# A change to a kernel

A Trainium2 kernel in raw Bass. Each change is traced through the code before it is run; then its result is given, and at the end why.

## The inputs

From the reference program:

~~~python
D_MODEL = 1024
BATCH = 1
SEQ = 1024
DEPTH = 2
GRID_W = 64
CTX_LEN = 256
D_MIX = 1024
HEAD_DIM = 64
EPS = 1e-6
A_GROUPS = 4
A_WIDTH = A_GROUPS * HEAD_DIM
CHUNK = 128
B_HEADS = 8
B_KV_HEADS = 2
B_GROUP = B_HEADS // B_KV_HEADS
B_WIDTH = B_HEADS * HEAD_DIM
B_KV_WIDTH = B_KV_HEADS * HEAD_DIM
Q_BLOCK = 128
ATTN_SCALE = HEAD_DIM ** -0.5
ROPE_THETA = 10000.0
HALF_ROT = HEAD_DIM // 2
ROPE_FREQS = HALF_ROT // 2
C_HEADS = 4
C_WIDTH = C_HEADS * HEAD_DIM
M_CHUNK = 128
F_BIAS_LO = 3.0
F_BIAS_HI = 6.0
SPLIT_SIZES = (A_WIDTH, A_WIDTH, A_WIDTH,
               B_WIDTH, B_KV_WIDTH, B_KV_WIDTH, B_WIDTH,
               C_WIDTH, C_WIDTH, C_WIDTH, C_WIDTH, C_WIDTH, 4 * C_HEADS)
D_IN = 3 * A_WIDTH + 2 * B_WIDTH + 2 * B_KV_WIDTH + 5 * C_WIDTH + 4 * C_HEADS
DEPTH_2 = 1
GLA_HEADS = 4
GLA_DK = 128
GLA_DV = 256
GLA_RANK = 16
GLA_TAU = 16.0
GLA_CHUNK = 64
GLA_QK = GLA_HEADS * GLA_DK
GLA_V = GLA_HEADS * GLA_DV
RET_HEADS = 4
RET_DK = 128
RET_DV = 256
def setup_inputs(seed=0):
    out = dict(first_inputs(seed))
    for name, value in second_inputs(seed + 1).items():
        if name != "x":
            out[name + "_2"] = value
    return out
def setup_inputs(seed=0):
    import zlib
    import numpy as np
    out = dict(_drawn_inputs(seed))
    spreads = {}
    factors = {'b_s': 8.0,
     'g_q': 8.0,
     'g_k': 8.0,
     'g_head': 5.52,
     'b_router_group_2': 3.547,
     'b_router_expert_2': 3.763}
    for name, (base, spread) in spreads.items():
        noise = np.random.default_rng([zlib.crc32(name.encode()), seed]).standard_normal(out[name].shape)
        drawn = base * np.exp(spread * noise) if base else spread * noise
        out[name] = __import__('jax').numpy.asarray(drawn.astype(out[name].dtype))
    for name, factor in factors.items():
        out[name] = (out[name] * factor).astype(out[name].dtype)
    return out
~~~

## The kernel

This version passes the check below. Parts that the changes do not touch are left out, as marked.

~~~python
from contextlib import ExitStack
import numpy as np
import concourse.bass as bass
from concourse import mybir
F32 = mybir.dt.float32
I32 = mybir.dt.int32
U32 = mybir.dt.uint32
ALU = mybir.AluOpType
ACT = mybir.ActivationFunctionType
AX = mybir.AxisListType.X
NC_T = 2
NL_T = 8
NT = NC_T + NL_T
T = NT * 128
ARENA = 53200
# ... lines 16 to 24 left out
        self.sem, self.step, self.n, self.at, self.counted = sem, step, 0, {}, False
    def by(self, *key):
        self.n += self.step
        assert self.at.setdefault(key, self.n) == self.n, key
        return self.sem, self.step
    def of(self, *key):
        return self.sem, (self.at[key] if self.counted else self.at.get(key, 1))
# ... lines 32 to 38 left out
    def seq(self, e, ins):
        self.n += 1
        ins.then_inc(self.sem, 1)
        e.wait_ge(self.sem, self.n)
# ... lines 43 to 51 left out
def bc(ap, n):
    return ap.unsqueeze(len(ap.shape)).broadcast_to(list(ap.shape) + [n])
def mid(ap, n):
    p, m = ap.shape
    return ap.unsqueeze(1).broadcast_to([p, n, m])
# ... lines 57 to 59 left out
        ins = e.matmul(out, l, r, start=(i == 0), stop=(i == n - 1))
# ... lines 61 to 63 left out
        ins = e.transpose(o, i, idn)
# ... lines 65 to 71 left out
        self.arena, self.at = arena, 0
# ... lines 73 to 87 left out
    before = None
# ... lines 89 to 92 left out
        before = u
    next(before, None)
    next(before, None)
def program(nc, I, out):
    with ExitStack() as ctx:
        arena = ctx.enter_context(nc.sbuf_tensor("arena", [128, ARENA], F32))
# ... lines 99 to 106 left out
        def signal(name, step=1):
# ... lines 108 to 116 left out
        P = [psum[:, i, :] for i in range(8)]
# ... lines 118 to 123 left out
        vo, ao, go = own("vector_step"), own("scalar_step"), own("gpsimd_step")
        met = {n: signal(n + "_met") for n in ("pe", "v", "a", "g")}
        def meet(e, who, stage):
            e.drain().then_inc(*met[who].by(stage))
            for n in met:
                if n != who:
                    e.wait_ge(*met[n].of(stage))
# ... lines 131 to 133 left out
        al = Arena(arena)
# ... lines 135 to 168 left out
        acop, aexp, arst = signal("a_copied"), signal("a_exponentials"), signal("a_rstd")
        vsta, vcop, vmul = signal("v_statistics"), signal("v_copied"), signal("v_products")
        gmul = signal("g_products")
# ... lines 172 to 213 left out
        def a_setup(e):
            e.wait_ge(*cv_in.of(1))
            e.wait_ge(*vmul.of("eps"))
            for i in range(2):
                if i:
                    e.wait_ge(*vmul.of("silu", 0))
                e.activation(ctmp, cvec[:, i], ACT.Exp, scale=-1.0).then_inc(*aexp.by("silu", i))
# ... lines 221 to 258 left out
        def v_ada_mod(e, n, g, bank):
            dst = (MODs[0], MODs[1], MOD2)[n]
            e.wait_ge(*turned.of("ada", n, g))
            d_ = dst[:, 4 * g:4 * g + 4, :]
            vo.seq(e, e.tensor_reduce(d_, bank.rearrange("p (a j x) -> p a x j", a=4, j=4)[:, :, 0:2, :], AX, ALU.add))
            e.tensor_tensor(d_, d_, bc(badd[n][:, 4 * g:4 * g + 4], 2), ALU.add).then_inc(*vmul.by("ada", n, g))
        al.at = top
# ... lines 266 to 302 left out
        def v_am(e, l):
# ... lines 304 to 306 left out
            e.tensor_tensor(AM, AM, bc(gns[:, l, :], 2), ALU.mult).then_inc(*vmul.by("am", l))
        def mod_of(l):
            return (MODs[0], MODs[1], MOD2)[l]
        def a_norm_out(e, l, t, b):
# ... lines 311 to 313 left out
            for j in range(4):
                ins = e.activation(xT[:, j, tile(t)], b[:, tile(j)], ACT.Identity,
                                   bias=mod_of(l)[:, j, v:v + 1], scale=AM[:, j, v:v + 1])
# ... lines 317 to 350 left out
        al.at = keep
# ... lines 352 to 392 left out
        def pe_gm(e, l):
            if l == 0:
                pe_gm_tile(e, l, 0)
            for p in range(NT // 2 + 1):
# ... lines 397 to 405 left out
                if p:
                    if p == 1:
                        e.wait_ge(*stage_in.of("gm", l))
                    for t in gm_pair(l, p - 1):
                        x_ = vu[:, t % 4, :]
# ... lines 411 to 464 left out
        def v_gm_tile(e, l, t):
            x_ = vu[:, t % 4, :]
# ... lines 467 to 476 left out
            e.tensor_tensor(t1, t1, x_, ALU.mult).then_inc(*vmul.by("gmarg", l, t))
# ... lines 478 to 498 left out
            e.tensor_reduce(st[:, 4:8], q4, AX, ALU.add).then_inc(*vsta.by("gm", l, t))
            yield
            e.wait_ge(*arst.of("gm", l, t))
            e.tensor_tensor(v4, v4, bc(st[:, 4:8], 64), ALU.mult).then_inc(*vmul.by("gmn", l, t))
# ... lines 503 to 534 left out
        al.at = keep
# ... lines 536 to 543 left out
        def qk_parts(t, kind):
            n = 2 if kind == "k" else 8
            x_ = KV[:, t, 0:128] if kind == "k" else qs[:, t % 4, :]
            y_, z_, st = t1b[:, t % 2, 0:64 * n], t2b[:, t % 2, 0:64 * n], stb[:, t % 2, 0:n]
# ... lines 548 to 581 left out
        def a_qk(e, l):
            def norm(t, kind):
                n, x_, y_, z_, st = qk_parts(t, kind)
# ... lines 585 to 617 left out
        def g_qk(e, l):
            def part(t, kind):
                n, x_, y_, z_, st = qk_parts(t, kind)
# ... lines 621 to 624 left out
                e.tensor_tensor(y_, x_, x_, ALU.mult).then_inc(*gmul.by("sq", l, t, kind))
# ... lines 626 to 642 left out
        def v_qk(e, l):
            e.wait_ge(*qk_in.of("qk", l))
            def part(t, kind):
                n, x_, y_, z_, st = qk_parts(t, kind)
# ... lines 647 to 649 left out
                e.tensor_reduce(st, y3, AX, ALU.add).then_inc(*vsta.by("qk", l, t, kind))
# ... lines 651 to 719 left out
        al.at = mark
# ... lines 721 to 753 left out
        def pe_att(e, l):
# ... lines 755 to 788 left out
            for u in range(len(units) + 3):
                if u < len(units):
# ... lines 791 to 794 left out
                    for r, a_, b_ in score_parts(l, u):
# ... lines 796 to 799 left out
                        if (r, b_) in ((0, T), (0, n - 256), (1, 256), (1, T)) or n < T:
                            ins.then_inc(*prod.by("scores", l, u, r, b_))
# ... lines 802 to 824 left out
        def v_att(e, l):
            units, last = att_units(l), None
            for u in range(len(units) + 3):
# ... lines 828 to 853 left out
                if x >= 0:
# ... lines 855 to 862 left out
                    e.tensor_reduce(att2, y4.rearrange("p r k d -> p r d k"), AX, ALU.add).then_inc(*vmul.by("att", l, x))
# ... lines 864 to 871 left out
        def a_att(e, l):
            units = att_units(l)
            for u in range(len(units) + 2):
# ... lines 875 to 879 left out
                if u < len(units):
                    n, st = att_tiles(l, u) * 128, sts[:, u % 6, :]
                    if u > 1:
                        e.wait_ge(*turned.of("P", l, u - 2, att_tiles(l, u - 2) // 2 - 1))
                    for r in (1, 0):
                        e.wait_ge(*vsta.of("att", l, u, r))
                        e.activation(Pm[:, u % 2, r * n:(r + 1) * n], att_scores(l, u, r), ACT.Exp, bias=st[:, 2 + r:3 + r],
                                     scale=0.125, accum_out=st[:, 4 + r:5 + r]).then_inc(*aexp.by("att", l, u, r))
# ... lines 888 to 899 left out
        al.at = keep
# ... lines 901 to 911 left out
        al.at = chunk_end
# ... lines 913 to 918 left out
        al.at = top
# ... lines 920 to 1024 left out
        def a_ml(e, l):
# ... lines 1026 to 1041 left out
            for p, t in enumerate(ML4):
# ... lines 1043 to 1047 left out
                if p == 0:
# ... lines 1049 to 1051 left out
                    e.activation(B, B, ACT.Ln, bias=1.0).then_inc(*aexp.by("soft", l))
# ... lines 1053 to 1079 left out
        def v_gate_rows(e, l):
# ... lines 1081 to 1100 left out
            e.tensor_tensor(NM, B, M, ALU.subtract).then_inc(*vsta.by("nm", l))
            e.wait_ge(*vsta.of("nm", l))
        def v_gate_ends(e, l):
            e.wait_ge(*gmul.of("stack", l))
            for d in range(2):
# ... lines 1106 to 1115 left out
                ins = e.tensor_tensor(by_chunk(stack[64 + 32 * d:68 + 32 * d, :]), by_chunk(Wd[r, :]),
                                      bc(frm[:, :, 0 if d else 127], 128), ALU.add)
            ins.then_inc(*vsta.by("stack", l))
            e.wait_ge(*vsta.of("stack", l))
            for d in range(2):
                r = rows4(d)
                ends = by_chunk(stack[r, :])[:, :, 0 if d else 127]
                ins = e.tensor_tensor(dx[r], bc(ends, 4), mid(ident[r, 32 * d:32 * d + 4], NT), ALU.mult)
# ... lines 1124 to 1143 left out
        def a_gate_cols(e, l):
# ... lines 1145 to 1152 left out
            for d in range(2):
                e.activation(colM[:, :, d, :], m3[:, :, 32 * d:32 * d + 4], ACT.Exp, scale=-1.0)
# ... lines 1155 to 1160 left out
        def g_kw(e, l, q):
# ... lines 1162 to 1167 left out
            e.tensor_tensor(kw[:, q % 4, :].rearrange("p (a h n) -> p a h n", a=2, h=2),
                            kc(c).rearrange("p a (h n) -> p a h n", h=2),
                            bc(colA[:, c, 2 + d, :].rearrange("p (a h) -> p a h", a=2), 64), ALU.mult
# ... lines 1171 to 1188 left out
        def v_inc(e, l, q):
# ... lines 1190 to 1194 left out
            for j in range(2):
                js = slice(65 * j, 65 * j + 65)
# ... lines 1197 to 1206 left out
        def g_arg(e, l, n):
            for d in range(2):
# ... lines 1209 to 1211 left out
                e.tensor_tensor(a3, a3, mid(mneg[:, d, :], 4), ALU.add).then_inc(*gmul.by("arg", l, d, n))
        def a_arg(e, l, n):
            c = tiles_of(l)[n]
            for d in range(2):
# ... lines 1216 to 1218 left out
                for h in range(4):
                    ins = e.activation(Dm[:, d, tile(h)], NMb[:, d, tile(h)], ACT.Exp, bias=colW[:, c, d, h:h + 1])
# ... lines 1221 to 1254 left out
        def v_scores(e, l, n):
# ... lines 1256 to 1259 left out
            for d in range(2):
                s = psum[:, 6:8, 260:390] if d else psum[:, 2:4, 256:386]
                ins = e.tensor_tensor(nd[:, d, :].rearrange("p (j r n) -> p r j n", j=2, r=2),
                                      s.rearrange("p r (j n) -> p r j n", j=2),
                                      bc(colA[:, c, d, :].rearrange("p (j r) -> p r j", r=2), 65), ALU.mult)
# ... lines 1265 to 1270 left out
        def v_heads(e, l, n):
            c, s_ = tiles_of(l)[n], scst[:, n % 2, 0:8]
# ... lines 1273 to 1278 left out
            vo.seq(e, e.scalar_tensor_tensor(s_, n8[:, :, 64], -1.0, n8[:, :, 64], ALU.mult, ALU.max))
            vo.seq(e, e.tensor_tensor(s_, s_, colM[:, c].rearrange("p d h -> p (d h)"), ALU.max))
            vo.seq(e, e.reciprocal(s_, s_))
            vo.seq(e, e.tensor_tensor(n8[:, :, 0:64], n8[:, :, 0:64], bc(s_, 64), ALU.mult))
# ... lines 1283 to 1286 left out
        def v_head_norm(e, l, n):
            e.wait_ge(*gmul.of("sq", l, n))
            e.tensor_reduce(scst[:, n % 2, 8:12], sqb.rearrange("p (h n) -> p h n", h=4), AX, ALU.add
# ... lines 1290 to 1293 left out
        def g_heads(e, l, n):
# ... lines 1295 to 1301 left out
            go.seq(e, e.tensor_tensor(H3, H3, bc(scst[:, n % 2, 8:12], 64), ALU.mult))
            go.seq(e, e.tensor_tensor(h_, h_, gh, ALU.mult))
# ... lines 1304 to 1343 left out
        def v_gate_diag(e, l, n):
# ... lines 1345 to 1348 left out
            for q in range(2):
# ... lines 1350 to 1352 left out
                e.tensor_tensor(dg[:, q], mid(ident, 4), bc(cols, 128), ALU.mult).then_inc(*vsta.by("gate_row", l, n, q))
# ... lines 1354 to 1483 left out
        def a_out(e, l):
# ... lines 1485 to 1491 left out
            def stats(key, t, src, s_):
# ... lines 1493 to 1495 left out
                e.activation(sqo, src, ACT.Square, accum_out=s_).then_inc(*arst.by(key + "s", l, t))
            def root(key, t, s_):
                e.wait_ge(*arst.of(key + "s", l, t))
                a_inv_root(e, s_, 1024).then_inc(*arst.by(key, l, t))
# ... lines 1500 to 1612 left out
        al.at = top
        xnT_2 = al(8, T)
        mask_at = al.at - 1024
        lmask, AF = al(8, 128), al(8)
        work = al.at
        OT, Yc = al(8, 1024), al(8, 1024)
        ret_work = al.at
# ... lines 1620 to 1622 left out
        al.at = work
        BF, BB, VT, KT, QT = [0, 0], [0, 0], [0, 0], [0, 0], [0, 0]
# ... lines 1625 to 1628 left out
        E, KF, KDF, KDB = al(T), al(2, 128), al(2, 128), al(2, 128)
# ... lines 1630 to 1655 left out
        def due(g, slots, after=0):
            return [(h, i) for h in range(4) for i, s in enumerate(slots) if SLOTS * h + s + after == g]
        def due_next(g, slots, after=0):
            first, later = slots
# ... lines 1660 to 1675 left out
        def sp_gla_const(e):
            sp_gg_weights(e, 0)
            e.wait_ge(*turned.of("norm", 2, 0, 1))
            e.dma_start(lmask, I["k_lmask"]).then_inc(*stage_in.by("lmask"))
# ... lines 1680 to 1702 left out
        LR_COLS = [slice(128 * NC_T, 128 * NC_T + 512), slice(0, 128 * NC_T), slice(128 * NC_T + 512, T)]
# ... lines 1704 to 1723 left out
        def pe_gla_z(e, h, i):
            d, n = divmod(i, 3)
            a_, b_ = COLS3[n]
# ... lines 1727 to 1734 left out
            e.matmul(z_bank(h, i)[:, 0:b_ - a_], WLR[:, d, :], LRT[:, a_:b_], start=True, stop=True).then_inc(*proj.by("z", h, i))
        def a_gla_z(e, h, i):
# ... lines 1737 to 1739 left out
            e.activation((BF, BB)[d][h % 2][:, a0:a1], z_bank(h, i)[:, 0:a1 - a0], ACT.Identity, bias=bz[:, 4 * d + h:4 * d + h + 1]
                         ).then_inc(*acop.by("z", h, i))
        def a_gla_soft(e, h, i):
            d, n = divmod(i, 3)
            if n == 0:
# ... lines 1745 to 1749 left out
                ao.seq(e, e.activation(E, (BF, BB)[d][h % 2], ACT.Abs))
            elif n == 1:
                ao.seq(e, e.activation(E, E, ACT.Exp, scale=-1.0))
            else:
                e.activation(E, E, ACT.Ln, bias=1.0).then_inc(*aexp.by("soft", h, d))
        def v_gla_decay(e, h, i):
            d, n = divmod(i, 3)
            b_ = (BF, BB)[d][h % 2]
            if n == 0:
                e.wait_ge(*aexp.of("soft", h, d))
                vo.seq(e, e.tensor_scalar(b_, b_, 0.0, 0.0625, ALU.min, ALU.mult))
                vo.seq(e, e.scalar_tensor_tensor(E, E, -0.0625, b_, ALU.mult, ALU.add))
                return
            for c in range(5 * n - 5, 5 * n):
                v_, e_ = b_[:, tile(c)], E[:, tile(c)]
                if d:
                    v_, e_ = v_[:, ::-1], e_[:, ::-1]
                ins = e.tensor_tensor_scan(v_, ones, e_, 0.0, ALU.mult, ALU.add)
# ... lines 1768 to 1773 left out
        def a_gla_end(e, h, i):
            b_, order = BB[h % 2], back_order()
            if i == 0:
                a_gla_dec(e, h, 1)
            for n in range(5 * i, min(5 * i + 5, NT - 1)):
                c = order[n]
                ins = e.activation(E[:, tile(c)], b_[:, tile(c)], ACT.Exp, scale=-1.0, bias=b_[:, 128 * c:128 * c + 1])
# ... lines 1781 to 1817 left out
        def a_gla_tile(e, h, f):
# ... lines 1819 to 1826 left out
            if t >= NC_T:
                ins = e.activation(tmb[:, f % 2, 0:128], b[:, 0:128], ACT.Copy, scale=float(128 ** -0.5))
# ... lines 1829 to 1871 left out
        def a_gla_forth_end(e, h, c):
            b_ = BF[h % 2]
# ... lines 1874 to 1879 left out
            e.activation(KF[:, c % 2, :], b_[:, tile(c)], ACT.Exp, scale=-1.0, bias=b_[:, 128 * c + 127:128 * c + 128]
# ... lines 1881 to 1928 left out
        def v_gla_differences(e, h, hf, n):
            f4, b4, q4, k4, rf, rb_ = gla_level(h, hf, n)
            qk_free(e, h, hf, n)
            e.tensor_tensor(q4[:, :, 1, :], f4[:, :, 1, :], rf, ALU.subtract)
            e.tensor_tensor(k4[:, :, 0, :], rf, f4[:, :, 0, :], ALU.subtract).then_inc(*vsta.by("level", h, hf, n))
        def g_gla_differences(e, h, hf, n):
# ... lines 1935 to 1937 left out
            e.tensor_tensor(q4[:, :, 0, :], b4[:, :, 0, :], rb_, ALU.subtract)
            e.tensor_tensor(k4[:, :, 1, :], rb_, b4[:, :, 1, :], ALU.subtract).then_inc(*gmul.by("level_arg", h, hf, n))
# ... lines 1940 to 1973 left out
        def v_gla_scores(e, h, s):
            hf, n = s // 8, s % 8 - 1
            ac3 = gla_half(h, hf)[4]
            if n < 0:
                e.wait_ge(*prod.of("diagonal", h, hf))
                if not (h or hf):
                    e.wait_ge(*stage_in.of("lmask"))
                e.tensor_tensor(ac3, P[0].rearrange("p (c t) -> p c t", c=4),
                                lmask[:, 7, :].unsqueeze(1).broadcast_to([128, 4, 128]), ALU.mult
# ... lines 1983 to 1986 left out
            e.copy_predicated(ac3, lmask[:, n, :].bitcast(I32).unsqueeze(1).broadcast_to([128, 4, 128]),
# ... lines 1988 to 2197 left out
        al.at = ret_work
# ... lines 2199 to 2210 left out
        gdg = lmask
# ... lines 2212 to 2313 left out
        al.at = ret_work
# ... lines 2315 to 2318 left out
        lm = lmask.rearrange("p a b -> p (a b)")
# ... lines 2320 to 2371 left out
        def a_ret_in(e, h):
            order = back_order()
            for p in range(NT + 1):
                if p < NT:
# ... lines 2376 to 2382 left out
                    ins = e.activation(tmr[:, i, 128:256], P[i][:, 128:256], ACT.Copy, scale=float(128 ** -0.5))
# ... lines 2384 to 2396 left out
        def v_ret_in(e, h):
            order = back_order()
            vo.seq(e, e.memset(Sfr[:, 0, :], 0.0))
            for p in range(NT + 1):
# ... lines 2401 to 2404 left out
                if NC_T <= p < NT:
# ... lines 2406 to 2408 left out
                    e.tensor_tensor(ty.rearrange("p (a d) -> p a d", a=2), tmr[:, i, :].rearrange("p (a d) -> p a d", a=2),
                                    mid(rope2[:, i, 0:128], 2), ALU.mult).then_inc(*vsta.by("ret_rope", h, p))
# ... lines 2411 to 2522 left out
        def v_ret_out(e, h):
            e.wait_ge(*stage_in.of("ret", h))
            v_ret_scores(e, h, NC_T)
            for c in range(NC_T, NT):
                i = c % 2
                g_, o_, s1, s2 = ggr[:, i, :], tmr[:, i, :], rst2[:, 4 * i:4 * i + 1], rst2[:, 4 * i + 1:4 * i + 2]
# ... lines 2529 to 2531 left out
                v_logsig(e, g_, gzr[:, i, :], g_).then_inc(*vsta.by("ret_gate", h, c))
                e.wait_ge(*aexp.of("ret_gates", h, c))
                e.tensor_tensor(g_, gzr[:, i, :], g_, ALU.mult).then_inc(*vmul.by("ret_gate", h, c))
# ... lines 2535 to 2542 left out
                e.scalar_tensor_tensor(o_, o_, s2, g_, ALU.mult, ALU.mult).then_inc(*vmul.by("ret_o", h, c))
# ... lines 2544 to 2572 left out
        def g_ret_out(e, h):
# ... lines 2574 to 2576 left out
            for c in range(NC_T, NT):
# ... lines 2578 to 2580 left out
                e.tensor_tensor(QFr[:, i, :].rearrange("p (d t) -> p d t", d=2), mid(qTr[:, ts], 2), rqd, ALU.mult
# ... lines 2582 to 2604 left out
        al.at = ret_work
        al.at = ret_work + 1024
        xr2, sq2, ss2 = al(2, 1024), al(1024), al(NL_T)
        gtr2 = arena[:, ret_work + 8192 + 2048:ret_work + 8192 + 3072]
# ... lines 2609 to 2624 left out
        def pe_out2(e):
            w = [weight(("out2", g), 512) for g in range(2)]
            for t in range(NL_T + 1):
                if t < NL_T:
                    for g in range(2):
                        if t >= 2:
                            e.wait_ge(*vmul.of("out2g", t - 2, g))
# ... lines 2632 to 2678 left out
        def a_out2(e):
            a_y2(e, NL_T - 1)
            for t in range(NL_T + 1):
                if t >= 2:
                    a_logits(e, t - 2)
                if t:
                    u = t - 1
                    e.wait_ge(*turned.of("hn", u, 0))
                    for j in range(4):
                        ins = e.activation(OT[:, j, tile(u)], P[4][:, tile(j)], ACT.Identity,
                                           bias=MOD2[:, 24 + j, 0:1], scale=AF[:, j:j + 1])
                    ins.then_inc(*acop.by("hn", u))
                if t < NL_T:
                    s_ = ss2[:, t:t + 1]
# ... lines 2693 to 2695 left out
                    e.activation(sq2, XO[:, t, :], ACT.Square, accum_out=s_).then_inc(*arst.by("out2s", t))
                    e.wait_ge(*arst.of("out2s", t))
                    a_inv_root(e, s_, 1024).then_inc(*arst.by("out2", t))
# ... lines 2699 to 2708 left out
        def v_out2(e):
# ... lines 2710 to 2712 left out
            for t in range(NL_T + 1):
                if t < NL_T:
                    for g in range(2):
                        e.wait_ge(*proj.of("out2", t, g))
                        e.tensor_tensor(XO[:, t, half(g)], OB[t % 2][g], gtr2[:, half(g)], ALU.mult
                                        ).then_inc(*vmul.by("out2g", t, g))
                        e.wait_ge(*rows_in[t % 2].of("res2", t))
                        e.wait_ge(*vmul.of("out2g", t, g))
# ... lines 2721 to 2731 left out
                if t < NL_T:
                    s_ = ss2[:, t:t + 1]
                    e.wait_ge(*arst.of("out2", t))
                    e.tensor_scalar(Yc[:, t, :], XO[:, t, :], s_, None, ALU.mult).then_inc(*vmul.by("hn", t))
# ... lines 2736 to 2743 left out
        def v_choose(e, a, b):
            n = b - a
            def step(ins):
                vo.seq(e, ins)
            def pick_first(oh, val, vmax, m, r_, t_):
                step(e.tensor_tensor(oh, val, bc(vmax, m), ALU.is_equal))
                step(e.tensor_tensor(oh, oh, mid(r_, n), ALU.mult))
                step(e.tensor_reduce(t_, oh, AX, ALU.max))
                step(e.tensor_tensor(oh, oh, bc(t_, m), ALU.is_equal))
            ts = slice(a, b)
            gl, el, g_, x_ = LG[:, ts, 0:4], LG[:, ts, 4:36], go_[:, ts], gx[:, ts]
            m1, m2, oh1, oh2, s_ = em[:, ts], em2[:, ts], OH[:, 0, ts], OH[:, 1, ts], s8[:, :, ts]
            e.wait_ge(*vmul.of("logits", b - 1))
            step(e.tensor_reduce(s_[:, 0], gl, AX, ALU.max))
            pick_first(g_, gl, s_[:, 0], 4, rev[:, 0:4], s_[:, 1])
            e.tensor_tensor(x_, gl, bc(s_[:, 0], 4), ALU.subtract).then_inc(*vsta.by("gx", a))
            step(e.tensor_scalar(g_, g_, -1.0, 1e30, ALU.add, ALU.mult))
            step(e.tensor_copy(m2, el))
            step(e.tensor_tensor(m1.rearrange("p t (g x) -> p (t g) x", g=4), m2.rearrange("p t (g x) -> p (t g) x", g=4),
                                 bc(g_.rearrange("p t g -> p (t g)"), 8), ALU.add))
            step(e.tensor_reduce(s_[:, 4], m1, AX, ALU.max))
            pick_first(oh1, m1, s_[:, 4], 32, rev[:, 4:36], s_[:, 5])
            step(e.scalar_tensor_tensor(m2, oh1, -3e30, m1, ALU.mult, ALU.add))
            step(e.tensor_reduce(s_[:, 6], m2, AX, ALU.max))
            pick_first(oh2, m2, s_[:, 6], 32, rev[:, 4:36], s_[:, 7])
# ... lines 2769 to 2771 left out
            for t in range(a, b):
                ins = e.tensor_tensor(PS[:, t + 1, :], PS[:, t, :], MS[:, t, :], ALU.add)
                if t < b - 1:
                    step(ins)
# ... lines 2776 to 2782 stand in the diff
        al.at = ret_work + 4104
        wr, br, rev, tri, iota, tokid, tk, thr = al(8, 36), al(36), al(36), al(128), al(128), al(8), al(2, 8), al(16)
# ... lines 2785 to 2791 stand in the diff
        assert al.at <= ret_work + 8192
# ... lines 2793 to 2798 stand in the diff
        sidx, gidx, widx, base = ints[:, 0:32], ints[:, 32:64], ints[:, 64:96], ints[:, 96:168]
        w12 = s8[:, 9:11, :]
        at_gu, at_dn = [wslot_at + 4096 * i for i in range(3)], [work + 2048 * i for i in range(4)]
        at_xgu, at_xdn = [ret_work, ret_work + 4096], [work + 8192 + 6144, mask_at]
        first_gu = wat[("gu", 0)]
        def sp_route(e):
# ... lines 2805 to 2807 left out
            e.dma_start(iota, I["k_iota"]).then_inc(*stage_in.by("k_iota"))
            e.dma_start(tokid, I["k_tokid"]).then_inc(*stage_in.by("k_tokid"))
            e.dma_start(wr, I["w_router"]).then_inc(*stage_in.by("route"))
        def pe_route(e):
# ... lines 2812 to 2814 left out
            e.matmul(b[:, 0:256], tri, MS.rearrange("p t x -> p (t x)"), start=True, stop=False)
            e.matmul(b[:, 0:256], ones, PS[:, 0:8, :].rearrange("p t x -> p (t x)"), start=False, stop=True)
            ins = e.matmul(b[:, 256:288], ones, PS[:, 8, :], start=True, stop=True)
            ins.then_inc(*prod.by("ranks"))
            e.wait_ge(*vsta.of("gate_row3"))
# ... lines 2820 to 2827 stand in the diff
            ins.then_inc(*prod.by("slots"))
            e.wait_ge(*acop.of("slots"))
            e.matmul(P[3][:, 0:NB], slT, foldb, start=True, stop=True).then_inc(*prod.by("slotsT"))
        def a_route(e):
            e.wait_ge(*vsta.of("gx", 0))
            e.wait_ge(*vsta.of("gx", 5))
            e.activation(gx, gx, ACT.Exp).then_inc(*aexp.by("gx"))
            e.wait_ge(*vsta.of("second"))
            e.activation(s8[:, 8, :], s8[:, 8, :], ACT.Exp).then_inc(*aexp.by("second"))
# ... lines 2837 to 2842 stand in the diff
            e.memset(lgT, 0.0).then_inc(*gmul.by("lgT"))
            for at, dst in (((at_gu[first_gu:] + at_gu[:first_gu], at_dn), rb), ((at_xgu, at_xdn), dl)):
                for i in range(2):
                    m = len(at[i])
                    for a in range(m):
                        ins = e.memset(dst[:, i, :].rearrange("p (a b) -> p a b", b=m)[:, :, a], float(at[i][a]))
            ins.then_inc(*gmul.by("places"))
            e.wait_ge(*gmul.of("places"))
            go.seq(e, e.tensor_tensor(dl, dl, rb, ALU.subtract))
            e.wait_ge(*stage_in.of("route"))
# ... lines 2853 to 2861 stand in the diff
        def v_weights(e):
            def step(ins):
                vo.seq(e, ins)
            step(e.reciprocal(s8[:, 3, :], s8[:, 2, :]))
            e.wait_ge(*aexp.of("second"))
            step(e.tensor_scalar(s8[:, 9, :], s8[:, 8, :], 1.0, None, ALU.add))
            step(e.reciprocal(s8[:, 9, :], s8[:, 9, :]))
            step(e.tensor_tensor(s8[:, 9, :], s8[:, 9, :], s8[:, 3, :], ALU.mult))
            step(e.tensor_tensor(s8[:, 10, :], s8[:, 9, :], s8[:, 8, :], ALU.mult))
        def v_route(e):
            def step(ins):
                vo.seq(e, ins)
            step(e.tensor_reduce(foldb, ident.rearrange("p (j x) -> p x j", j=4), AX, ALU.add))
            v_logits(e, NL_T - 1)
            v_choose(e, 5, 8)
            e.tensor_tensor(s8[:, 8, :], s8[:, 6, :], s8[:, 4, :], ALU.subtract).then_inc(*vsta.by("second"))
            for j in range(8):
# ... lines 2879 to 2888 stand in the diff
            step(e.tensor_tensor_scan(Xi, nx, zero, 0.0, ALU.add, ALU.add))
            step(e.tensor_tensor_scan(Fi, fr, zero, 0.0, ALU.add, ALU.add))
            step(e.tensor_tensor(xst, Xi, nx, ALU.subtract))
# ... lines 2892 to 2909 stand in the diff
            step(e.tensor_reduce(s_, tmp, AX, ALU.add))
            step(e.tensor_scalar(g_, b_, 2.0, None, ALU.is_ge))
# ... lines 2912 to 2925 stand in the diff
            step(e.tensor_reduce(xe, cmp, AX, ALU.add))
            e.wait_ge(*prod.of("slotsT"))
            step(e.tensor_scalar(gs[:, 2, :], P[3][:, 0:NB], 0.0, 4096.0, ALU.is_equal, ALU.mult))
            step(e.scalar_tensor_tensor(gs[:, 0, :], P[3][:, 0:NB], -1.0, gs[:, 2, :], ALU.add, ALU.add))
            step(e.tensor_scalar(gs[:, 1, :], gs[:, 0, :], 1024.0, -1024.0, ALU.is_ge, ALU.mult))
            step(e.tensor_tensor(gs[:, 1, :], gs[:, 1, :], gs[:, 0, :], ALU.add))
            e.tensor_copy(ints[:, 0:64].rearrange("p (a b) -> p a b", a=2), gs[:, 0:2, :]).then_inc(*vsta.by("rows"))
            step(e.tensor_scalar(FX, iota[:, 0:32], nF, None, ALU.mult))
            step(e.tensor_tensor(cmp, mid(FX, 32), bc(rq, 32), ALU.is_lt))
            step(e.tensor_reduce(vx, cmp, AX, ALU.add))
            step(e.scalar_tensor_tensor(vx, vx, nF, rq, ALU.mult, ALU.subtract))
            step(e.tensor_scalar(vx, vx, nX, None, ALU.is_lt))
            step(e.tensor_tensor(vx, vx, fr, ALU.mult))
            step(e.tensor_scalar(wf, vx, -8192.0, 8192.0, ALU.mult, ALU.add))
            step(e.scalar_tensor_tensor(wf, xe, 128.0, wf, ALU.mult, ALU.add))
            step(e.tensor_scalar(wf, wf, tokid[:, 0:1], None, ALU.add))
# ... lines 2942 to 2950 stand in the diff
        hT = [Yc[:, 0, 512 + 256 * i:768 + 256 * i].rearrange("p (f t) -> p f t", f=2) for i in range(2)]
        def sp_experts(e):
            freed = [proj.of("merge_m", "br", 1, 7), proj.of("out2", 7, 0), proj.of("out2", 7, 1)]
            e.wait_ge(*proj.of("logits", NL_T - 1))
            for n in range(NB):
# ... lines 2956 to 2961 left out
                e.dma_start(arena[:, at_dn[n % 4]:at_dn[n % 4] + 2048], I["w_dn"][tile(n), :]).then_inc(*dn_in[n % 4].by(n))
# ... lines 2963 to 2973 left out
                                 ).then_inc(*xgu_in[n % 2].by(n))
        def g_further_down(e, n):
            if n >= 2:
                e.wait_ge(*prod.of("down", n - 2, 1))
# ... lines 2978 to 2983 stand in the diff
            g_further_up(e, 1)
            for n in range(NB + 1):
                if n + 3 < NB:
                    g_gather(e, n + 3)
# ... lines 2988 to 2996 left out
        def pe_turn(e, n):
            e.wait_ge(*xg_in[n % 4].of(n))
            for h in range(2):
                if n:
                    e.wait_ge(*(vcop if h else acop).of("x", n - 1))
                turn(e, [(P[h][:, tile(j)], xg[n % 4][:, tile(4 * h + j)]) for j in range(4)], ident
# ... lines 3003 to 3008 stand in the diff
            e.wait_ge(*acop.of("x", n))
            e.wait_ge(*vcop.of("x", n))
            if n >= 2:
                e.wait_ge(*vmul.of("hidden", n - 2))
            for k in range(8):
                if n == 0 and k == 4:
                    pe_turn(e, 1)
                e.matmul(b[0:64, :], x_[:, k, 0:64], arena[:, bass.ds(at + 512 * k, 512)], start=(k == 0), stop=(k == 7))
                ins = e.matmul(b[64:128, :], x_[:, k, 64:128], gu[:, k, :], start=(k == 0), stop=(k == 7))
# ... lines 3018 to 3024 left out
        def pe_down(e, n):
            i, dn = n % 2, at_dn[n % 4]
            at = e.value_load(base[0:1, 36 + n:37 + n], min_val=0, max_val=ARENA - 2048)
# ... lines 3028 to 3030 left out
            for g in range(2):
                if n:
                    e.wait_ge(*vcop.of("down", n - 1, g))
                for f in range(2):
                    o = 1024 * f + 512 * g
                    e.matmul(P[5 + g][0:64, :], hT[i][:, f, 0:64], arena[:, bass.ds(at + o, 512)], start=(f == 0), stop=(f == 1))
                    ins = e.matmul(P[5 + g][64:128, :], hT[i][:, f, 64:128], arena[:, dn + o:dn + o + 512],
# ... lines 3038 to 3050 left out
        def a_turn(e, n):
# ... lines 3052 to 3054 left out
            for j in range(4):
                ins = e.activation(xb[n % 2][:, j, :], P[0][:, tile(j)], ACT.Identity, bias=MOD2[:, 24 + j, 0:1],
                                   scale=AF[:, j:j + 1])
            ins.then_inc(*acop.by("x", n))
        def a_experts(e):
            a_turn(e, 0)
            a_turn(e, 1)
            for n in range(NB + 1):
                if n < NB:
# ... lines 3064 to 3066 left out
                    e.activation(sg[n % 2], P[2 + n % 2][:, 0:256], ACT.Exp, scale=-1.0).then_inc(*aexp.by("up", n))
# ... lines 3068 to 3123 left out
        def a_final(e):
            for i in range(NL_T + 2):
                if i < NL_T:
                    e.wait_ge(*y1_in[i].of(i))
                    e.activation(Yc[:, i, :], Yc[:, i, :], ACT.Copy, scale=w12[:, 0, i:i + 1]).then_inc(*acop.by("first", i))
                if 1 <= i <= NL_T:
                    t = i - 1
                    e.wait_ge(*vmul.of("final_x", t))
                    ao.seq(e, e.activation(sq3, Yc[:, t, :], ACT.Square, accum_out=ss3[:, t:t + 1]))
# ... lines 3133 to 3149 left out
        def tensor(e):
            pe_ada0(e)
            for l in range(DEPTH):
                pe_gm(e, l)
                meet(e, "pe", ("gm", l))
                pe_qk(e, l)
                meet(e, "pe", ("qk", l))
                pe_att(e, l)
                meet(e, "pe", ("att", l))
                pe_ml(e, l)
                pe_out(e, l)
                meet(e, "pe", ("layer", l))
            pe_gla(e)
            meet(e, "pe", ("gla",))
            pe_merge(e, "bg")
            meet(e, "pe", ("merged", "bg"))
            pe_ret(e)
            meet(e, "pe", ("ret",))
# ... lines 3168 to 3174 stand in the diff
            v_setup(e)
            v_ada0(e)
            for l in range(DEPTH):
                v_gm(e, l)
                meet(e, "v", ("gm", l))
                v_qk(e, l)
                meet(e, "v", ("qk", l))
                v_att(e, l)
                meet(e, "v", ("att", l))
                v_ml(e, l)
                v_out(e, l)
                meet(e, "v", ("layer", l))
            v_af(e)
            v_gla(e)
            meet(e, "v", ("gla",))
            v_merge(e, "bg")
            meet(e, "v", ("merged", "bg"))
            v_ret(e)
            meet(e, "v", ("ret",))
# ... lines 3194 to 3200 stand in the diff
        def scalar(e):
            e.preload_act_table_set("natural_log_exp_and_others")
            a_setup(e)
            for l in range(DEPTH):
                a_gm(e, l)
                meet(e, "a", ("gm", l))
                a_qk(e, l)
                meet(e, "a", ("qk", l))
                a_att(e, l)
                meet(e, "a", ("att", l))
                a_ml(e, l)
                a_out(e, l)
                meet(e, "a", ("layer", l))
            a_gla(e)
            meet(e, "a", ("gla",))
            a_merge(e, "bg")
            meet(e, "a", ("merged", "bg"))
            a_ret(e)
            meet(e, "a", ("ret",))
# ... lines 3220 to 3226 stand in the diff
        def gpsimd(e):
            g_pad(e, 0, pad0)
            for l in range(DEPTH):
                if l == 0:
                    g_norm(e)
                meet(e, "g", ("gm", l))
                g_qk(e, l)
                meet(e, "g", ("qk", l))
                g_pad(e, l + 1, pad1)
                meet(e, "g", ("att", l))
                g_ml(e, l)
                g_out(e, l)
                meet(e, "g", ("layer", l))
            g_gla(e)
            meet(e, "g", ("gla",))
            g_merge(e, "bg")
            meet(e, "g", ("merged", "bg"))
            g_ret(e)
# ... lines 3245 to 3251 stand in the diff
            sp_setup(e)
            sp_rows_in(e)
            for l in range(DEPTH):
                sp_gm(e, l)
# ... lines 3256 to 3279 left out
def second_inputs(r, x):
# ... lines 3281 to 3288 left out
    gq, gk, gv, gg, lf, lb, rq, rk, rv, rg, mg, mr = part
    q, v = [slice(h * 128, (h + 1) * 128) for h in range(4)], [slice(h * 256, (h + 1) * 256) for h in range(4)]
    r["w_gla"] = _groups(w, [np.concatenate([gq[q[h]], gk[q[h]], gv[v[h]]]) for h in range(4)])
    r["w_gg"] = _groups(w, [gg[v[h]] for h in range(4)])
    r["w_ret"] = _groups(w, [np.concatenate([rq[q[h]], rk[q[h]], rv[v[h]]]) for h in range(4)])
# ... lines 3294 to 3316 left out
def _constants():
# ... lines 3318 to 3335 left out
    row, col = (tok // 64).astype(np.float32), (tok % 64).astype(np.float32)
    f = (np.float32(10000.0) ** (-np.arange(16, dtype=np.float32) / np.float32(16))).astype(np.float32)
    tab = np.zeros((1024, 128), np.float32)
    for n, p in enumerate((row, col)):
# ... lines 3340 to 3348 left out
    for n, p in enumerate((row, col)):
# ... lines 3350 to 3379 left out
def _inputs(x):
# ... lines 3381 to 3386 left out
    w_in = [[] for _ in W1]
# ... lines 3388 to 3409 left out
def _flat(r):
    out = {}
    for k, v in r.items():
        if isinstance(v, list):
            out.update(_flat({f"{k}_{i}": a for i, a in enumerate(v)}))
# ... lines 3415 to 3417 left out
def _named(r, nc, prefix=""):
    out = {}
    for k, v in (r.items() if isinstance(r, dict) else enumerate(r)):
        name = f"{prefix}{k}"
        if isinstance(v, (dict, list)):
            out[k] = _named(v, nc, name + "_")
# ... lines 3424 to 3436 left out
~~~

## The check

Each version is built for the chip and then run in the instruction-level simulator with its race detector on. The run must end, and the outputs must be finite and agree with the reference within bounds. A version can fail by a data race, a semaphore race, a deadlock, NaN or inf, wrong values, a read of memory that it has not written, or a refusal by the build. The simulator fills memory that was never written with NaN and refuses most reads of bytes that still belong to an earlier tile.

## Change 1, to the kernel above

~~~diff
--- before.py
+++ after.py
@@ -2776,7 +2776,7 @@
             ins.then_inc(*vsta.by("chosen", a))
             e.wait_ge(*vsta.of("chosen", a))
         al.at = ret_work
-        R, C, nx, fr, Xi, Fi, xst, rq, xe, vx, wf, zero, FX = al(8, 32), *[al(32) for _ in range(12)]
+        nx, fr, Xi, Fi, xst, rq, xe, vx, wf, zero, FX = [al(32) for _ in range(11)]
         pj, bs, gs, tmp, cb, cx = al(10, 16), al(2, 36), al(3, 32), al(16, 32), al(16, 15), al(32, 14)
         slT, cmp = al(128), al(32, 32)
         assert al.at <= ret_work + 4096
@@ -2785,7 +2785,7 @@
         rb, dl, LG, go_, gx, PS = al(2, 36), al(2, 36), al(8, 36), al(8, 4), al(8, 4), al(9, 32)
         foldb = al(32)
         late = al.at
-        BL, SL, dg3 = al(16, 32), al(16, 128), lmask
+        BL, dg3 = al(16, 32), lmask
         assert al.at <= ret_work + 8192
         al.at = late + 512
         em, em2, OH, MS, lgT, foldl = al(8, 32), al(8, 32), al(2, 8, 32), al(8, 32), al(128), al(36)
@@ -2793,6 +2793,7 @@
         al.at = ret_work
         guO, XG = al(2, 4096), al(3, 1024)
         sg = [al(256) for _ in range(2)]
+        SL = arena[:, ret_work + 8192:ret_work + 10240].rearrange("p (a b) -> p a b", a=16)
         xg = [XG[:, i, :] for i in range(3)] + [Yc[:, 1, :]]
         sl = sel4.rearrange("p a b -> p (a b)")
         s8, ints = sl[:, 0:96].rearrange("p (a b) -> p a b", a=12), sl[:, 96:264].bitcast(I32)
@@ -2820,8 +2821,9 @@
             for j in range(8):
                 ins = e.matmul(P[6 + j // 4][:, tile(j % 4)], ones, dg3[:, j, :], start=True, stop=True)
             ins.then_inc(*prod.by("gate_row3"))
+            e.wait_ge(*vmul.of("slots"))
             for hf in range(2):
-                e.wait_ge(*vmul.of("slots", hf))
+                e.wait_ge(*acop.of("masks", 2 * hf + 1))
                 for n in range(8 * hf, 8 * hf + 8):
                     j = n % 4
                     ins = e.matmul(P[5][32 * j:32 * j + 32, 0:128], BL[:, n, :], SL[:, n, :], start=(n < 4), stop=(n >= 12))
@@ -2837,6 +2839,15 @@
             e.wait_ge(*prod.of("gate_row3"))
             for g in range(2):
                 e.activation(gtr3[:, half(g)], P[6 + g], ACT.Copy)
+            row = pj[:, 8, :]
+            e.wait_ge(*vsta.of("row"))
+            e.wait_ge(*gmul.of("cleared"))
+            for i in range(4):
+                s_ = SL[:, 4 * i:4 * i + 4, :]
+                for n in range(4 * i, 4 * i + 4):
+                    ins = e.activation(SL[:, n, :], iota, ACT.Abs, bias=row[:, n:n + 1], scale=1.0)
+                ao.seq(e, ins)
+                e.activation(s_, s_, ACT.Relu, bias=1.0, scale=-1.0).then_inc(*acop.by("masks", i))
             e.wait_ge(*prod.of("slots"))
             e.activation(slT, P[5][:, 0:128], ACT.Copy).then_inc(*acop.by("slots"))
         def g_route(e):
@@ -2853,9 +2864,10 @@
             for j in range(2):
                 e.tensor_scalar(tk[:, j, :], tokid, 1.0 + 1024 * j, None, ALU.add)
             e.tensor_scalar(thr, iota[:, 0:16], 64.0, 64.0, ALU.mult, ALU.add).then_inc(*gmul.by("tables"))
+            e.wait_ge(*vmul.of("out2g", NL_T - 1, 1))
+            e.memset(XG, 0.0).then_inc(*gmul.by("cleared"))
             for t in range(NL_T):
                 e.wait_ge(*hn_out[t].of(t))
-            go.seq(e, e.memset(XG, 0.0))
             e.wait_ge(*vsta.of("rows"))
             g_gather(e, 0)
             g_gather(e, 1)
@@ -2879,10 +2891,24 @@
                 ins = e.tensor_scalar(dg3[:, j, :], ident, MOD2[:, 40 + j, 0:1], None, ALU.mult)
             ins.then_inc(*vsta.by("gate_row3"))
             step(e.memset(zero, 0.0))
+            e.wait_ge(*aexp.of("gx"))
+            step(e.tensor_reduce(s8[:, 2, :], gx, AX, ALU.add))
+            r_, e_, x_, b_, q_, s_, g_, d_, row, z_ = [pj[:, n, :] for n in range(10)]
+            OHf = OH.rearrange("p j t x -> p (j t) x")
+            tmp2, OH2 = tmp.rearrange("p (j t) x -> p j (t x)", j=2), OH.rearrange("p j t x -> p j (t x)")
+            for j in range(2):
+                ins = e.tensor_scalar(e_[:, 8 * j:8 * j + 8], s8[:, 5 + 2 * j, :], -1.0, 32.0, ALU.mult, ALU.add)
+            step(ins)
             e.wait_ge(*gmul.of("tables"))
             e.wait_ge(*prod.of("ranks"))
-            step(e.tensor_copy(R, P[4][:, 0:256].rearrange("p (t x) -> p t x", t=8)))
-            step(e.tensor_copy(C, P[4][:, 256:288]))
+            R, C = P[4][:, 0:256], P[4][:, 256:288]
+            step(e.tensor_tensor(tmp2, OH2, mid(R, 2), ALU.mult))
+            step(e.tensor_reduce(r_, tmp, AX, ALU.add))
+            step(e.tensor_tensor(cb, bc(r_, 15), mid(thr[:, 0:15], 16), ALU.is_ge))
+            step(e.tensor_reduce(b_, cb, AX, ALU.add))
+            step(e.scalar_tensor_tensor(row, b_, 64.0, r_, ALU.mult, ALU.subtract))
+            step(e.tensor_scalar(z_, b_, 0.0, 64.0, ALU.is_equal, ALU.mult))
+            e.tensor_tensor(row, row, z_, ALU.subtract).then_inc(*vsta.by("row"))
             step(e.tensor_tensor(cx, bc(C, 14), mid(thr[:, 1:15], 32), ALU.is_gt))
             step(e.tensor_reduce(nx, cx, AX, ALU.add))
             step(e.tensor_scalar(fr, C, 64.0, None, ALU.is_le))
@@ -2892,18 +2918,8 @@
             nX, nF = Xi[:, 31:32], zero[:, 0:1]
             step(e.tensor_scalar(nF, Fi[:, 31:32], 1.0, None, ALU.max))
             step(e.tensor_scalar(FX, Fi, 1.0, nX, ALU.add, ALU.mult))
-            r_, e_, x_, b_, q_, s_, g_, d_, row, z_ = [pj[:, n, :] for n in range(10)]
-            OHf = OH.rearrange("p j t x -> p (j t) x")
-            tmp2, OH2 = tmp.rearrange("p (j t) x -> p j (t x)", j=2), OH.rearrange("p j t x -> p j (t x)")
-            step(e.tensor_tensor(tmp2, OH2, mid(R.rearrange("p t x -> p (t x)"), 2), ALU.mult))
-            step(e.tensor_reduce(r_, tmp, AX, ALU.add))
-            for j in range(2):
-                ins = e.tensor_scalar(e_[:, 8 * j:8 * j + 8], s8[:, 5 + 2 * j, :], -1.0, 32.0, ALU.mult, ALU.add)
-            step(ins)
             step(e.tensor_tensor(tmp, OHf, mid(xst, 16), ALU.mult))
             step(e.tensor_reduce(x_, tmp, AX, ALU.add))
-            step(e.tensor_tensor(cb, bc(r_, 15), mid(thr[:, 0:15], 16), ALU.is_ge))
-            step(e.tensor_reduce(b_, cb, AX, ALU.add))
             step(e.scalar_tensor_tensor(q_, b_, -1.0, x_, ALU.add, ALU.add))
             step(e.tensor_scalar(q_, q_, nF, None, ALU.mult))
             step(e.tensor_tensor(tmp, mid(FX, 16), bc(q_, 32), ALU.is_le))
@@ -2912,14 +2928,8 @@
             step(e.tensor_tensor(d_, s_, e_, ALU.subtract))
             step(e.tensor_tensor(d_, d_, g_, ALU.mult))
             step(e.tensor_tensor(s_, e_, d_, ALU.add))
-            step(e.scalar_tensor_tensor(row, b_, -64.0, r_, ALU.mult, ALU.add))
-            step(e.tensor_scalar(z_, b_, 0.0, 64.0, ALU.is_equal, ALU.mult))
-            step(e.tensor_tensor(row, row, z_, ALU.add))
             step(e.tensor_tensor(BL, mid(iota[:, 0:32], 16), bc(s_, 32), ALU.is_equal))
-            step(e.tensor_tensor(BL, BL, bc(tk.rearrange("p j t -> p (j t)"), 32), ALU.mult))
-            for hf in range(2):
-                ns = slice(8 * hf, 8 * hf + 8)
-                e.tensor_tensor(SL[:, ns], mid(iota, 8), bc(row[:, ns], 128), ALU.is_equal).then_inc(*vmul.by("slots", hf))
+            e.tensor_tensor(BL, BL, bc(tk.rearrange("p j t -> p (j t)"), 32), ALU.mult).then_inc(*vmul.by("slots"))
             step(e.tensor_scalar(rq, Fi, nX, None, ALU.mult))
             step(e.tensor_scalar(FX, Xi, nF, None, ALU.mult))
             step(e.tensor_tensor(cmp, mid(FX, 32), bc(rq, 32), ALU.is_lt))
@@ -2942,9 +2952,7 @@
             step(e.tensor_copy(widx, wf))
             step(e.tensor_tensor(bs[:, :, 0:32], mid(vx, 2), dl[:, :, 0:32], ALU.mult))
             step(e.tensor_tensor(bs[:, :, 0:32], bs[:, :, 0:32], rb[:, :, 0:32], ALU.add))
-            step(e.tensor_copy(base.rearrange("p (a b) -> p a b", a=2)[:, :, 0:32], bs[:, :, 0:32]))
-            e.wait_ge(*aexp.of("gx"))
-            step(e.tensor_reduce(s8[:, 2, :], gx, AX, ALU.add))
+            e.tensor_copy(base.rearrange("p (a b) -> p a b", a=2)[:, :, 0:32], bs[:, :, 0:32]).then_inc(*vsta.by("base"))
         xb = [Yc[:, 2 + i, :].rearrange("p (k t) -> p k t", k=8) for i in range(2)]
         yo = [Yc[:, 4 + i, :] for i in range(2)]
         hd = [Yc[:, 0, 256 * i:256 * i + 256] for i in range(2)]
@@ -2978,6 +2986,7 @@
             e.indirect_dma_start(arena[:, at_xdn[n % 2]:at_xdn[n % 2] + 2048], None, I["w_dn"], rows_of(widx, n),
                                  bounds_check=4095, oob_is_err=False).then_inc(*xdn_in[n % 2].by(n))
         def g_experts(e):
+            e.wait_ge(*vsta.of("base"))
             g_further_up(e, 0)
             g_gather(e, 2)
             g_further_down(e, 0)
@@ -3003,6 +3012,8 @@
                      ).then_inc(*turned.by("x", n, h))
         def pe_up(e, n):
             gu, x_, b = weight(("gu", n), 512), xb[n % 2], P[2 + n % 2]
+            if n == 0:
+                e.wait_ge(*vsta.of("base"))
             at = e.value_load(base[0:1, n:n + 1], min_val=0, max_val=ARENA - 4096)
             e.wait_ge(*w_ready(("gu", n)))
             e.wait_ge(*xgu_in[n % 2].of(n))
@@ -3168,7 +3179,6 @@
             pe_merge(e, "br")
             pe_out2(e)
             pe_route(e)
-            meet(e, "pe", ("routed",))
             pe_experts(e)
             meet(e, "pe", ("experts",))
         def vector(e):
@@ -3194,7 +3204,6 @@
             v_merge(e, "br")
             v_out2(e)
             v_route(e)
-            meet(e, "v", ("routed",))
             v_experts(e)
             meet(e, "v", ("experts",))
             v_final(e)
@@ -3220,7 +3229,6 @@
             a_merge(e, "br")
             a_out2(e)
             a_route(e)
-            meet(e, "a", ("routed",))
             a_experts(e)
             meet(e, "a", ("experts",))
             a_final(e)
@@ -3245,7 +3253,6 @@
             meet(e, "g", ("ret",))
             g_merge(e, "br")
             g_route(e)
-            meet(e, "g", ("routed",))
             g_experts(e)
             meet(e, "g", ("experts",))
         def sync(e):
~~~

### Trace

1. Hunks in order.
 - Route tables: `R`, `C` leave the allocation at `ret_work`.
 - `SL` leaves the `late` area; `BL` stays.
 - `SL` becomes a view of `arena[ret_work+8192 : ret_work+10240]`.
 - pe_route: one wait `vmul.of("slots")`, then `acop.of("masks", 2*hf+1)` per half.
 - a_route: builds `SL` by Abs and Relu after `vsta "row"` and `gmul "cleared"`.
 - g_route: `memset(XG)` moves before the `hn_out` waits, after `vmul.of("out2g", NL_T-1, 1)`, and signals "cleared".
 - v_route: the gx sum, `e_`, `r_`, `b_`, `row` move up; R and C are read in bank P[4]; `row` changes sign; `BL` signals "slots".
 - The tail signals `vsta "base"`; g_experts and pe_up(0) wait on it.
 - `meet("routed")` goes from four engines.

2. Space. Removing R (256) and C (32) shrinks the first area. In the `late` area `BL` takes late..late+512, and `em` starts at late+512 as before. The old `SL` there covered `em`, `OH`, `MS`; that overlap is gone, so no live table loses bytes.

3. Where is the new `SL`? `guO` is 2×4096 from `ret_work`, so `XG` covers ret_work+8192..+11264. `SL` is exactly XG[0] and XG[1]. `gtr2` is ret_work+10240..+11264, which is XG[2].

4. Does the early memset hit `gtr2` while it is read? Its printed reader is `e.tensor_tensor(XO..., OB[t % 2][g], gtr2[:, half(g)]...)`, whose last trip is t=7, g=1 and increments `out2g` on completion. The memset waits for that key. Earlier occupants of +8192..+10240 sit in left-out lines. Printed out2 buffers run ret_work+1024..+4104 (2048+1024+8), outside it. The key also follows PE's `proj.of("out2", 7, 1)`, hence PE's earlier work, and Vector's previous trips.

5. ACT writing `SL` over the memset: it waits `gmul.of("cleared")`. Can the gathers overwrite `SL` while TensorE reads it? `g_gather(e, 0)` follows `vsta.of("rows")`. Vector gives "rows" after `prod.of("slotsT")`; PE gives that after `acop.of("slots")`; ACT gives that after `prod.of("slots")`, on the last SL matmul. The gather is therefore ordered behind SL's last read. The dropped `go.seq` matters equally little: gather-after-memset runs through cleared, masks, slots, rows.

6. XG is no longer zero where a gather skips a row: XG[0..1] hold mask values, XG[2] zero. Are these finite? Relu(1−|integer|) yields 0 or 1, so a skipped row transposes to finite numbers. Buffers reused by n=4 onward already carry old tokens in skipped rows, so zero was not a meaning the padding rows relied on.

7. Values of the mask. Old row = r − 64b + z. New: `scalar_tensor_tensor(row, b_, 64.0, r_, mult, subtract)` gives 64b − r, then minus z, so it is the exact negative. ACT computes |iota + row|, then Relu(1 − that). With r=70, b=1: row=−6; at iota 6 the result is 1, at 5 or 7 it is 0. With r=3, b=0, z=64: row=−67, so column 67. Small integers stay exact in fp32, as in the is_equal form.

8. Legality on ACT. `func(scale*in+bias)` takes a `[P,1]` bias; the Trainium skill's ScalarE activation page says relu and abs appear in every table set. `bias=1.0` is already used with Ln. The Relu in place follows `ao.seq` on the fourth Abs, whose predecessors are on the same FIFO engine. Four trips signal masks 0..3; PE hf=0 waits mask 1 (tiles 0..7), hf=1 mask 3 (8..15).

9. Is `iota` loaded when ACT reads it? "row" comes after Vector's wait for `tables`, and `tables` follows GpSimd's read of iota after `stage_in.of("route")`, a cumulative count covering the `k_iota` transfer issued before it. `row` itself, `pj[:, 8, :]`, has no writer after "row".

10. R and C in PSUM. `mid(R, 2)` has R [128,256], giving [128,2,256], matching `OH2` and `tmp2`. Only one input of each op is PSUM, so the PSUM page's one-tensor limit holds. `cx` uses `bc(C, 14)` and `fr` reads C; no later use remains. Does any engine touch P[4] meanwhile? PE writes P[6], P[7], P[5], P[3]; ACT reads P[6], P[7], P[5]. Those are other banks. The expert matmuls start only after "rows", past both reads.

11. Moved Vector reads. `e_` needs s8[5], s8[7], stepped in `v_choose`. `OH` likewise. `tmp` is reduced to `r_` with a step before `OHf*xst` overwrites it; `b_` is ready before `q_`. `cb` has shape (16,15). The gx reduction waits `aexp.of("gx")`, and ACT's needed "gx" keys 0 and 5 were given earlier in Vector's order. Unstepped ops (row, BL, base) have no later Vector reader of their output in the printed lines; `s8[:, 2]` stays stepped for `v_weights`.

12. Could the waits form a circle? GpSimd: tables, out2g, cleared. Vector: gx, tables, ranks, row, slots, slotsT. PE: ranks, gate_row3, slots wait, masks, slots. ACT: gx, second, gate_row3, row, cleared, masks, slots. Each awaited signal sits earlier in its giver's stream than anything needing this waiter; PE's ranks do not need gx.

13. Removed meets, by engine. GpSimd: `g_further_up` writes `guO`, over pj, slT, tables, OH, MS. `vsta.of("base")` follows every Vector use, and through slotsT every PE and ACT use; GpSimd's own table writes precede Vector's `tables` wait or come before `base`'s reads of `dl`, `rb`. `widx` precedes "base". `g_further_down(1)` writes from `mask_at`, over dg3, last read before `gate_row3`.

14. PE: `pe_turn(0)` writes P[0], P[1] after `xg_in`, which follows "rows", hence `v_out2` and ACT's copies. P[3] for n=1 comes after Vector's P[3] reads, which precede "rows". P[5], P[6] were read by ACT before "slots". `value_load(base...)` at n=0 waits "base"; later loads on PE inherit it.

15. ACT and Vector: `a_turn(0)` writes Yc[:,2]; its x comes through `turned`, after a gather issued behind all `hn_out` waits, so the stores from Yc are done. `g_gather` into Yc[:,1] is likewise behind them. `sg` lies at ret_work+11264, above the tables the Vector tail still uses. Any left-out wait on the "routed" key cannot be judged.

16. No fault follows from the printed lines. The riskiest access is ACT's write of `SL` over XG; `e.wait_ge(*gmul.of("cleared"))` and the "rows" chain close it. The remaining doubt is unseen occupants of those bytes and hidden expert waits. The forecast is a pass.

Verdict before the run: it passes the check (chance of passing: 85 in 100).

### Result

The version passed the check. It also gave the right result on a Trainium2 chip.

## Why change 1 passed

A near version failed with a data race:

~~~text
RaceCondition: Single-core race (core 0)
WRITE(arena) without proper synchronization with prior op READ(arena) which is DVE instruction #3346, but this WRITE is only synchronized with DVE instructions through #3345. The current op is SDMA packets on SWDGE queue 0 (qPoolDynamic) engines 0,1,2,3,4,5,6,7,8,9,10,11,12,13,14,15 (#5 on engine 0).
Prior Instruction I-23747 : DVE TensorReduce wait:S[a_exponentials]>=647 out=[dt.float32@arena_set+272:[[53200, 128], [1, 8]]] in=[dt.float32@arena_set+46496:[[53200, 128], [4, 8], [1, 4]]] op=AluOpType.add axis=AxisListType.X  update:S[vector_step]++1
[cut]
~~~

From that version to this one:

~~~diff
--- before.py
+++ after.py
@@ -2892,4 +2892,6 @@
             ins.then_inc(*vsta.by("gate_row3"))
             step(e.memset(zero, 0.0))
+            e.wait_ge(*aexp.of("gx"))
+            step(e.tensor_reduce(s8[:, 2, :], gx, AX, ALU.add))
             r_, e_, x_, b_, q_, s_, g_, d_, row, z_ = [pj[:, n, :] for n in range(10)]
             OHf = OH.rearrange("p j t x -> p (j t) x")
@@ -2952,6 +2954,4 @@
             step(e.tensor_tensor(bs[:, :, 0:32], bs[:, :, 0:32], rb[:, :, 0:32], ALU.add))
             e.tensor_copy(base.rearrange("p (a b) -> p a b", a=2)[:, :, 0:32], bs[:, :, 0:32]).then_inc(*vsta.by("base"))
-            e.wait_ge(*aexp.of("gx"))
-            step(e.tensor_reduce(s8[:, 2, :], gx, AX, ALU.add))
         xb = [Yc[:, 2 + i, :].rearrange("p (k t) -> p k t", k=8) for i in range(2)]
         yo = [Yc[:, 4 + i, :] for i in range(2)]
~~~

The easiest place to break was `gx`. Counting from `al.at = ret_work + 4104`, the tables ahead of it put `gx` at ret_work+5224. That lies inside `at_xgu[1]`, which starts at ret_work+4096 and is filled by GpSimd's indirect DMA.

With `meet("routed")` gone, the order printed for those DMAs against late Vector reads is `e.wait_ge(*vsta.of("base"))` in g_experts. A Vector read issued after the copy that signals "base" is not covered.

In the near version the sum `step(e.tensor_reduce(s8[:, 2, :], gx, AX, ALU.add))` stood after that copy. The message names a DVE TensorReduce reading `[4, 8], [1, 4]`, the shape of `gx`, as #3346. It says the queue-0 DMA write was synchronized only through #3345, which fits the "base" copy. The DMA is likely `g_further_up(e, 1)`; the message does not name its destination.

Here the sum follows `step(e.memset(zero, 0.0))`, ahead of "base", and `step` waits for its completion. In the kernel before the change the sum was last, but `meet(e, "v", ("routed",))` protected it.

Deciding rule: a signal orders only instructions up to its own. This comes from the message together with the code.

The trace in hindsight. The forecast was right. Step 13 decided it, with "`vsta.of("base")` follows every Vector use"; step 11 had followed the moved `gx` sum and noted that it stays stepped. Neither joined the two to show that `gx` lies under `at_xgu[1]`, and step 16 named `SL` over `XG` as the riskiest access instead. Steps 4 and 15 rested partly on left-out lines; the pass settles, for the simulator, the doubts about earlier occupants and hidden waits on the "routed" key. The chip result was also right.

To carry over. When an all-engine meeting is replaced by a single signal, list every read of the bytes the later DMA overwrites and check that each one stands before the signalling instruction, reads left at the tail included.
